# A change to a kernel

A Trainium2 kernel in Tile. Each change is traced through the code before it is run; then its result is given, and at the end why.

## The inputs

From the reference program:

~~~python
D_MODEL = 2048
BATCH = 1
SEQ = 512
DEPTH = 2
HEAD_DIM = 128
RET_HEADS = 6
RET_W = RET_HEADS * HEAD_DIM
RET_CHUNK = 128
DIFF_HEADS = 4
DIFF_QK = HEAD_DIM // 2
DIFF_W = DIFF_HEADS * HEAD_DIM
Q_BLOCK = 128
LRU_W = 768
LRU_BLOCKS = 8
LRU_BW = LRU_W // LRU_BLOCKS
CONV_W = 4
LRU_C = 8.0
D_MIX = RET_W + DIFF_W + LRU_W
SPLIT_SIZES = (RET_W, RET_W, RET_W, RET_W,
               DIFF_W, DIFF_W, DIFF_W, DIFF_W,
               LRU_W, LRU_W)
D_IN = sum(SPLIT_SIZES)
ROPE_THETA = 10000.0
EPS = 1e-6
kernel_name = "hybrid_retention_diffattn_rglru_block"
_drawn_inputs = setup_inputs
def setup_inputs(seed: int = 0) -> dict:
    key = jax.random.key(seed)
    ks = jax.random.split(key, 20)
    f32 = jnp.float32
    x = jax.random.normal(ks[0], (BATCH, SEQ, D_MODEL), f32)
    positions = jnp.broadcast_to(jnp.arange(SEQ, dtype=jnp.int32), (BATCH, SEQ))
    pre_norm_g = 1.0 + 0.05 * jax.random.normal(ks[1], (DEPTH, D_MODEL), f32)
    w_in = jax.random.normal(ks[2], (DEPTH, D_MODEL, D_IN), f32) * (D_MODEL ** -0.5)
    diff_lambda_q1 = 0.1 * jax.random.normal(ks[3], (DEPTH, DIFF_QK), f32)
    diff_lambda_k1 = 0.1 * jax.random.normal(ks[4], (DEPTH, DIFF_QK), f32)
    diff_lambda_q2 = 0.1 * jax.random.normal(ks[5], (DEPTH, DIFF_QK), f32)
    diff_lambda_k2 = 0.1 * jax.random.normal(ks[6], (DEPTH, DIFF_QK), f32)
    diff_subln_g = 1.0 + 0.05 * jax.random.normal(ks[7], (DEPTH, HEAD_DIM), f32)
    lru_conv_w = jax.random.normal(ks[8], (DEPTH, CONV_W, LRU_W), f32) * (CONV_W ** -0.5)
    lru_conv_b = 0.01 * jax.random.normal(ks[9], (DEPTH, LRU_W), f32)
    lru_wa = jax.random.normal(ks[10], (DEPTH, LRU_BLOCKS, LRU_BW, LRU_BW), f32) * (LRU_BW ** -0.5)
    lru_ba = 0.01 * jax.random.normal(ks[11], (DEPTH, LRU_W), f32)
    lru_wx = jax.random.normal(ks[12], (DEPTH, LRU_BLOCKS, LRU_BW, LRU_BW), f32) * (LRU_BW ** -0.5)
    lru_bx = 0.01 * jax.random.normal(ks[13], (DEPTH, LRU_W), f32)
    u = jax.random.uniform(ks[14], (DEPTH, LRU_W), f32, minval=0.9, maxval=0.999)
    s = u ** (1.0 / LRU_C)
    lru_lambda = jnp.log(s) - jnp.log1p(-s)
    w_out = jax.random.normal(ks[15], (DEPTH, D_MIX, D_MODEL), f32) * (D_MIX ** -0.5)
    post_norm_g = 1.0 + 0.05 * jax.random.normal(ks[16], (DEPTH, D_MODEL), f32)
    return {"x": x, "positions": positions, "pre_norm_g": pre_norm_g, "w_in": w_in,
            "diff_lambda_q1": diff_lambda_q1, "diff_lambda_k1": diff_lambda_k1,
            "diff_lambda_q2": diff_lambda_q2, "diff_lambda_k2": diff_lambda_k2,
            "diff_subln_g": diff_subln_g, "lru_conv_w": lru_conv_w, "lru_conv_b": lru_conv_b,
            "lru_wa": lru_wa, "lru_ba": lru_ba, "lru_wx": lru_wx, "lru_bx": lru_bx,
            "lru_lambda": lru_lambda, "w_out": w_out, "post_norm_g": post_norm_g}
def setup_inputs(seed=0):
    import zlib
    import numpy as np
    out = dict(_drawn_inputs(seed))
    spreads = {}
    factors = {'lru_ba': 49.682, 'lru_bx': 29.224}
    for name, (base, spread) in spreads.items():
        noise = np.random.default_rng([zlib.crc32(name.encode()), seed]).standard_normal(out[name].shape)
        drawn = base * np.exp(spread * noise) if base else spread * noise
        out[name] = __import__('jax').numpy.asarray(drawn.astype(out[name].dtype))
    for name, factor in factors.items():
        out[name] = (out[name] * factor).astype(out[name].dtype)
    return out
~~~

## The kernel

This version passes the check below.

~~~python
import math
from collections import deque
from itertools import chain
from contextlib import ExitStack
from fractions import Fraction
import numpy as np
import concourse.bass as bass
import concourse.tile as tile
from concourse import mybir
from concourse._compat import with_exitstack
F32 = mybir.dt.float32
F32R = mybir.dt.float32r
I32 = mybir.dt.int32
BF16 = mybir.dt.bfloat16
AF = mybir.ActivationFunctionType
ALU = mybir.AluOpType
AX = mybir.AxisListType
PSUM = bass.MemoryType.PSUM
DRAM = bass.MemoryType.DRAM
P = 128
DM = 2048
S = 512
DEPTH = 2
NK = DM // P
NT = S // P
D_IN = 6656
D_MIX = 2048
RET_H = 6
DIFF_H = 4
LRU_W = 768
LRU_T = LRU_W // P
BW = 96
EPS = 1e-6
NU = 77
WBUFS = 3
NWARM = 12
C_RQ, C_RV, C_RG, C_DQ, C_DK, C_DV, C_DG, C_LX = 0, 1536, 2304, 3072, 3584, 4096, 4608, 5120
PP_G, PP_CW, PP_CB, PP_BA, PP_BX, PP_LAM, PP_SUB, PP_SB, PP_N = 0, 16, 40, 46, 52, 58, 64, 65, 69
CP_INV, CP_SGN, CP_KW, CP_KD, CP_G1, CP_G2, CP_N = 0, 1, 2, 8, 14, 20, 26
CM_ID, CM_RET, CM_DIFF, CM_N = 0, 128, 256, 768
_INV_RET = [
    1065353216, 1063071321, 1061099790, 1059396409, 1057924709, 1056341746, 1054144565, 1052246229,
    1050606087, 1049189025, 1047353397, 1045237791, 1043409929, 1041830679, 1040466226, 1038387316,
    1036350251, 1034590252, 1033069632, 1031712886, 1029442674, 1027481237, 1025786578, 1024322413,
    1022704600, 1020518671, 1018630055, 1016998312, 1015588504, 1013719326, 1011614550, 1009796049,
    1008224885, 1006867417, 1004756202, 1002729568, 1000978578, 999465745, 998072996, 995814407,
    993863012, 992177030, 990720361, 989067887, 986893149, 985014201, 983390812, 981988222,
    980085658, 977991660, 976182470, 974619350, 973268833, 971125476, 969109218, 967367195,
    965862107, 964433539, 962186513, 960245111, 958567761, 957118550, 955431585, 953267991,
]
_INV_DIFF = [
    1065353216, 1061157137, 1058010522, 1054337179, 1050798235, 1047712803, 1043732615, 1040747895,
    1036831949, 1033475085, 1030116802, 1026341397, 1023510243, 1019364175, 1016180025, 1012562930,
    1008981770, 1005959600, 1001931932, 998911607, 995049016, 991652109, 988353832, 984533390,
    981668463, 977573004, 974350870, 970790693, 967166816, 964208661, 960132947, 957076594,
]
def _pieces(scale, bits, count):
    rest = Fraction(62831853071795864769252867665590057683943387987502, 10 ** 49) * scale
    unit = Fraction(2) ** int(rest).bit_length()
    out = []
    for _ in range(count):
        unit /= 2 ** bits
        q = rest // unit * unit
        rest -= q
        out.append(float(q))
    return out
class Pass:
    def __init__(self, form, wsrc, kts, banks, act, evac, defer=False):
        self.form, self.wsrc, self.kts = form, wsrc, kts
        self.banks, self.act, self.evac, self.defer = banks, act, evac, defer
@with_exitstack
def tile_hybrid_trunk(ctx, tc, x, xt, pos, ppar, lamqk, w_in, gw, w_out, postg, cp, cm, out):
    nc = tc.nc
    V, A, G, T = nc.vector, nc.scalar, nc.gpsimd, nc.tensor
    ctx.enter_context(tc.manual_schedule(engines={mybir.EngineType.SP}))
    const = ctx.enter_context(tc.tile_pool(name="const", bufs=1))
    up = ctx.enter_context(tc.tile_pool(name="up", bufs=NU))
    wp = ctx.enter_context(tc.tile_pool(name="wp", bufs=WBUFS))
    tp = ctx.enter_context(tc.tile_pool(name="tp", bufs=8))
    pb = ctx.enter_context(tc.tile_pool(name="pb", bufs=4, space=PSUM))
    pm = ctx.enter_context(tc.tile_pool(name="pm", bufs=3, space=PSUM))
    pa = ctx.enter_context(tc.tile_pool(name="pa", bufs=1, space=PSUM))
    dp = ctx.enter_context(tc.tile_pool(name="dp", bufs=1, space=DRAM))
    uid = [0]
    def nm(s):
        uid[0] += 1
        return f"{s}_{uid[0]}"
    def U(s, dt=F32):
        return up.tile([P, S], dt, tag="u", name=nm(s))
    def tiny(s, n):
        t = tp.tile([P, 32], F32, tag="tiny", name=nm(s))
        return t[:, :n]
    def SM(s):
        return pm.tile([P, S], F32, tag="sm", name=nm(s))
    x2 = x.rearrange("b s d -> (b s) d")
    out2 = out.rearrange("b s d -> (b s) d")
    xs = dp.tile([S, DM], F32, name="xs")
    cmt = const.tile([P, CM_N], F32, name="cmt")
    cpt = const.tile([P, CP_N], F32, name="cpt")
    ident = cmt[:, CM_ID:CM_ID + P]
    mret = cmt[:, CM_RET:CM_RET + P]
    pp = []
    for l in range(DEPTH):
        pp.append(const.tile([P, PP_N], F32, name=f"pp{l}"))
    nc.scalar.dma_start(pp[0], ppar[0])
    nc.gpsimd.dma_start(cmt[:, :256], cm[:, :256])
    mhalf = const.tile([P, 8], F32, name="mhalf")
    G.memset(mhalf, -0.5)
    ones = const.tile([P, 1], F32, name="ones")
    G.memset(ones, 1.0)
    passes = []
    chunk_list = []
    chunk_tiles = {}
    loaded = [0]
    def load_chunk(i):
        p, c = chunk_list[i]
        raw = wp.tile([P, 2, S], F32, tag="raw", name=nm("raw"))
        hi = wp.tile([P, 2, S], F32R, tag="whi", name=nm("whi"))
        lo = wp.tile([P, 2, S], F32R, tag="wlo", name=nm("wlo"))
        src = p.wsrc[c].rearrange("p (k c) -> p k c", k=2)
        for a, b in (((0, 1), (1, 2)) if i == 0 else ((0, 2),)):
            if i == 0:
                load_xt(a)
            nc.sync.dma_start(raw[:, a:b, :], src[:, a:b, :])
            A.copy(hi[:, a:b, :], raw[:, a:b, :])
            V.tensor_tensor(lo[:, a:b, :], raw[:, a:b, :], hi[:, a:b, :], op=ALU.subtract)
        chunk_tiles[i] = (hi, lo)
    def ensure(i):
        while loaded[0] <= min(i, len(chunk_list) - 1):
            load_chunk(loaded[0])
            loaded[0] += 1
    side = deque()
    def pump(n=1):
        for _ in range(n):
            for g in list(side)[:2]:
                try:
                    next(g)
                except StopIteration:
                    side.remove(g)
    def drain():
        while side:
            pump()
    cbase = [0]
    def run_pass(p):
        nb = len(p.banks)
        ps = {b: pb.tile([P, S], F32, tag="big", name=nm("big")) for b in p.banks}
        nch = len(p.kts) // 2
        base = cbase[0]
        cbase[0] += nch
        cnt = {b: 0 for b in p.banks}
        total = len(p.kts) * 3
        def mm(c, b):
            hi, lo = chunk_tiles[base + c]
            for kk in range(2):
                ah, al = p.act[p.kts[2 * c + kk]]
                for wt, at in ((hi, ah), (hi, al), (lo, ah)):
                    if p.form == "A":
                        lhsT, rhs = wt[:, kk, b * P:(b + 1) * P], at
                    else:
                        lhsT, rhs = at[:, b * P:(b + 1) * P], wt[:, kk, :]
                    T.matmul(ps[b], lhsT=lhsT, rhs=rhs, start=(cnt[b] == 0), stop=(cnt[b] == total - 1))
                    cnt[b] += 1
            if cnt[b] == total:
                p.evac(b, ps[b])
        order = []
        rest = 0
        if p.defer:
            order += [(c, b) for c in range(2) for b in p.banks[:2]]
            order += [(c, b) for b in p.banks[2:] for c in range(2)]
            rest = 2
        tail = nch - (2 if nb == 4 else 3)
        for c in range(rest, tail):
            order += [(c, b) for b in p.banks]
        for b in p.banks:
            order += [(c, b) for c in range(tail, nch)]
        for n, (c, b) in enumerate(order):
            ensure(base + max(c, n // nb) + 2)
            mm(c, b)
            if n % 2 == 1:
                pump()
        for c in range(nch):
            del chunk_tiles[base + c]
    cos_r = const.tile([P, S], F32, name="cos_r")
    sin_r = const.tile([P, S], F32, name="sin_r")
    cos_d = const.tile([P, S], F32, name="cos_d")
    sin_d = const.tile([P, S], F32, name="sin_d")
    magic = 12582912.0
    def tables():
        pi_ = U("posi", I32)
        nc.gpsimd.dma_start(pi_, pos.rearrange("b s -> (b s)").partition_broadcast(P))
        nc.gpsimd.dma_start(cpt, cp)
        nc.gpsimd.dma_start(cmt[:, 256:], cm[:, 256:])
        nc.gpsimd.dma_start(pp[1], ppar[1])
        r = U("ang")
        V.tensor_copy(r, pi_)
        V.tensor_scalar(r, r, cpt[:, CP_INV:CP_INV + 1], None, op0=ALU.mult)
        yield
        tau = 2.0 * math.pi
        def turns(src, unit):
            k = U("turn")
            V.tensor_scalar(k, src, 1.0 / unit, magic, op0=ALU.mult, op1=ALU.add)
            V.tensor_scalar(k, k, -magic, None, op0=ALU.add)
            return k
        def take(k, piece):
            V.scalar_tensor_tensor(r, k, -piece, r, op0=ALU.mult, op1=ALU.add)
        pA = _pieces(32768, 10, 6)
        pB = _pieces(1, 8, 6)
        pC = _pieces(1, 16, 3)
        k1 = turns(r, tau * 32768)
        take(k1, pA[0])
        take(k1, pA[1])
        yield
        k2 = turns(r, tau)
        take(k2, pB[0])
        take(k2, pB[1])
        take(k1, pA[2])
        yield
        k3 = turns(r, tau)
        take(k3, pC[0])
        take(k2, pB[2])
        take(k1, pA[3])
        yield
        k4 = turns(r, tau)
        take(k4, pC[0])
        take(k4, pC[1])
        take(k3, pC[1])
        yield
        for k, q in ((k2, pB[3]), (k1, pA[4]), (k2, pB[4]), (k1, pA[5]), (k2, pB[5]), (k3, pC[2]), (k4, pC[2])):
            take(k, q)
        lim = 3.1415925
        V.tensor_scalar(r, r, lim, -lim, op0=ALU.min, op1=ALU.max)
        yield
        rc = U("rc")
        V.scalar_tensor_tensor(rc, r, -1.0, r, op0=ALU.mult, op1=ALU.max)
        V.tensor_scalar(rc, rc, -1.0, math.pi / 2, op0=ALU.mult, op1=ALU.add)
        yield
        A.activation(sin_r[0:64, :], r[0:64, :], AF.Sin)
        A.activation(sin_r[64:128, :], r[0:64, :], AF.Sin, scale=-1.0)
        A.activation(cos_r[0:64, :], rc[0:64, :], AF.Sin)
        A.activation(cos_r[64:128, :], rc[0:64, :], AF.Sin)
        yield
        sg = cpt[64:128, CP_SGN:CP_SGN + 1]
        A.activation(sin_d[0:64, :], r[64:128, :], AF.Sin, scale=sg)
        A.activation(sin_d[64:128, :], r[64:128, :], AF.Sin, scale=sg)
        A.activation(cos_d[0:64, :], rc[64:128, :], AF.Sin)
        A.activation(cos_d[64:128, :], rc[64:128, :], AF.Sin)
        yield
    ssx = const.tile([P, NT, 4], F32, name="ssx")
    ssy = const.tile([P, NT, 4], F32, name="ssy")
    rstd = const.tile([P, NT], F32, name="rstd")
    junk = const.tile([P, S], F32, name="junk")
    lamneg = const.tile([P, DEPTH], F32, name="lamneg")
    lruc = const.tile([P, DEPTH, LRU_T], F32, name="lruc")
    subg = const.tile([P, DEPTH], F32, name="subg")
    def rsqrt_mean(dst, src, n, w):
        t = tiny("ms", w)
        V.tensor_scalar(t, src, 1.0 / n, EPS, op0=ALU.mult, op1=ALU.add)
        G.tensor_tensor(dst, t, mhalf[:, :w], op=ALU.pow)
    def layer_params(l):
        lam_init = 0.8 - 0.6 * math.exp(-0.3 * l)
        lq = U("lq")
        nc.gpsimd.dma_start(lq[:, :256], lamqk[l].partition_broadcast(P))
        d = tiny("dots", 2)
        for j in range(2):
            V.tensor_tensor(lq[:, 256 + 64 * j:320 + 64 * j], lq[:, 128 * j:128 * j + 64],
                            lq[:, 128 * j + 64:128 * j + 128], op=ALU.mult)
            V.tensor_reduce(d[:, j:j + 1], lq[:, 256 + 64 * j:320 + 64 * j], op=ALU.add, axis=AX.X)
        yield
        two = tiny("two", 8)
        V.memset(two, 2.0)
        log2e = 1.4426950408889634
        V.tensor_scalar(d, d, log2e, None, op0=ALU.mult)
        e = tiny("e", 2)
        G.tensor_tensor(e, two[:, :2], d, op=ALU.pow)
        yield
        V.tensor_tensor(lamneg[:, l:l + 1], e[:, 1:2], e[:, 0:1], op=ALU.subtract)
        V.tensor_scalar(lamneg[:, l:l + 1], lamneg[:, l:l + 1], -lam_init, None, op0=ALU.add)
        V.tensor_scalar(subg[:, l:l + 1], pp[l][:, PP_SUB:PP_SUB + 1], 1.0 - lam_init, None, op0=ALU.mult)
        lam = pp[l][:, PP_LAM:PP_LAM + LRU_T]
        na = tiny("na", LRU_T)
        V.tensor_scalar(na, lam, -1.0, None, op0=ALU.mult)
        V.tensor_tensor(na, na, lam, op=ALU.min)
        V.tensor_scalar(na, na, log2e, None, op0=ALU.mult)
        u = tiny("u", LRU_T)
        G.tensor_tensor(u, two[:, :LRU_T], na, op=ALU.pow)
        yield
        den = tiny("den", LRU_T)
        V.tensor_scalar(den, u, 2.0, None, op0=ALU.add)
        V.reciprocal(den, den)
        V.tensor_tensor(u, u, den, op=ALU.mult)
        s2 = tiny("s2", LRU_T)
        V.tensor_tensor(s2, u, u, op=ALU.mult)
        acc = tiny("acc", LRU_T)
        V.tensor_scalar(acc, s2, 1.0 / 19, 1.0 / 17, op0=ALU.mult, op1=ALU.add)
        for n in (15, 13, 11, 9, 7, 5, 3, 1):
            V.tensor_tensor(acc, acc, s2, op=ALU.mult)
            V.tensor_scalar(acc, acc, 1.0 / n, None, op0=ALU.add)
        V.tensor_tensor(acc, acc, u, op=ALU.mult)
        mn = tiny("mn", LRU_T)
        V.tensor_scalar(mn, lam, 0.0, None, op0=ALU.min)
        V.scalar_tensor_tensor(acc, acc, -2.0, mn, op0=ALU.mult, op1=ALU.add)
        V.tensor_scalar(lruc[:, l, :], acc, 8.0, None, op0=ALU.mult)
        yield
    def layer_rstd(st):
        ss = tiny("ss", NT)
        V.tensor_reduce(ss, ssx, op=ALU.add, axis=AX.X)
        rsqrt_mean(rstd, ss, DM, NT)
        yield
        ps = SM("rsb")
        for tb in range(NT):
            rb = tp.tile([P, P], F32, tag="rb", name=nm("rb"), bufs=2)
            V.tensor_copy(rb, rstd[:, tb:tb + 1].to_broadcast([P, P]))
            T.transpose(ps[:, tb * P:(tb + 1) * P], rb, ident)
        st["rsb"] = U("rsb")
        V.tensor_copy(st["rsb"], ps)
        yield
    def rope(st, raw, dst, key, kind):
        t2 = U("rt2")
        if kind == "ret":
            V.tensor_tensor(t2[64:128, :], raw[0:64, :], sin_r[0:64, :], op=ALU.mult)
            V.tensor_tensor(t2[0:64, :], raw[64:128, :], sin_r[64:128, :], op=ALU.mult)
            G.tensor_tensor(raw, raw, cos_r, op=ALU.mult)
        else:
            for a, b in ((0, 32), (32, 0), (64, 96), (96, 64)):
                V.tensor_tensor(t2[b:b + 32, :], raw[a:a + 32, :], sin_d[a:a + 32, :], op=ALU.mult)
            G.tensor_tensor(raw, raw, cos_d, op=ALU.mult)
        G.tensor_tensor(raw, raw, t2, op=ALU.add)
        dst[key] = raw
        yield
    def evac_rope(st, ps, dst, key, kind):
        raw = U("qk")
        V.tensor_tensor(raw, ps, st["rsb"], op=ALU.mult)
        side.append(rope(st, raw, dst, key, kind))
    def diff_attention(l, st):
        dq, dk, dv = st["dq"], st["dk"], st["dv"]
        st["dod"] = {}
        units = [(i, h) for i in range(NT) for h in range(DIFF_H)]
        s0s, s1s, wts, accs, pws = {}, {}, {}, {}, {}
        def stage_a(i, h):
            n = (i + 1) * P
            if h == 0:
                s0s[i] = tiny("s0", 4)
                s1s[i] = tiny("s1", 4)
            mx = tiny("mx", 2)
            prob = []
            sc = []
            for c in range(2):
                ps = SM("sc")
                sc.append(ps)
                T.matmul(ps[:, :n], lhsT=dq[h][c * 64:(c + 1) * 64, i * P:(i + 1) * P],
                         rhs=dk[h][c * 64:(c + 1) * 64, :n], start=True, stop=True)
            for c in range(2):
                V.tensor_tensor_reduce(out=sc[c][:, :n], in0=sc[c][:, :n],
                                       in1=cmt[:, CM_DIFF + S - n:CM_DIFF + S], scale=1.0, scalar=-3e38,
                                       op0=ALU.add, op1=ALU.max, accum_out=mx[:, c:c + 1])
            V.tensor_scalar(mx, mx, -0.125, None, op0=ALU.mult)
            for c, sums in ((0, s0s[i]), (1, s1s[i])):
                p = U("pr")
                A.activation(p[:, :n], sc[c][:, :n], AF.Exp, bias=mx[:, c:c + 1], scale=0.125,
                             accum_out=sums[:, h:h + 1])
                prob.append(p)
            cc = tiny("cc", 1)
            V.reciprocal(cc, s1s[i][:, h:h + 1])
            V.scalar_tensor_tensor(cc, cc, lamneg[:, l:l + 1], s0s[i][:, h:h + 1], op0=ALU.mult, op1=ALU.mult)
            V.scalar_tensor_tensor(prob[0][:, :n], prob[1][:, :n], cc, prob[0][:, :n], op0=ALU.mult, op1=ALU.add)
            pws[i, h] = prob[0]
        def stage_b(i, h):
            n = (i + 1) * P
            w = pws.pop((i, h))
            ps = SM("wT")
            for kb in range(i + 1):
                T.transpose(ps[:, kb * P:(kb + 1) * P], w[:, kb * P:(kb + 1) * P], ident)
            wt = U("wT")
            A.copy(wt[:, :n], ps[:, :n])
            wts[i, h] = wt
        def stage_c(i, h):
            if h == 0:
                accs[i] = pa.tile([P, S], F32, tag="acc", name=nm("acc"))
            wt = wts.pop((i, h))
            for kb in range(i + 1):
                T.matmul(accs[i][:, h * P:(h + 1) * P], lhsT=wt[:, kb * P:(kb + 1) * P],
                         rhs=dv[kb][:, h * P:(h + 1) * P], start=(kb == 0), stop=(kb == i))
            if h == DIFF_H - 1:
                o = U("dod")
                V.tensor_copy(o, accs[i])
                sq = U("dsq")
                A.activation(sq, accs[i], AF.Square)
                ss = tiny("dss", 4)
                V.tensor_reduce(ss, sq.rearrange("p (h e) -> p h e", h=DIFF_H), op=ALU.add, axis=AX.X)
                r0 = tiny("r0", 4)
                V.reciprocal(r0, s0s[i])
                V.tensor_tensor(ss, ss, r0, op=ALU.mult)
                V.tensor_tensor(ss, ss, r0, op=ALU.mult)
                f = tiny("df", 4)
                rsqrt_mean(f, ss, P, 4)
                V.tensor_tensor(f, f, r0, op=ALU.mult)
                o3 = o.rearrange("p (h e) -> p h e", h=DIFF_H)
                V.tensor_tensor(o3, o3, f[:, :, None].to_broadcast([P, DIFF_H, P]), op=ALU.mult)
                st["dod"][i] = o
        for n in range(len(units) + 2):
            if n < len(units):
                stage_a(*units[n])
            if 0 <= n - 1 < len(units):
                stage_b(*units[n - 1])
            if 0 <= n - 2 < len(units):
                stage_c(*units[n - 2])
            yield
            if units[min(n, 15)][0] >= 2:
                yield
    def evac_dv(st):
        def f(tb, ps):
            t = U("dv")
            A.activation(t, ps, AF.Identity, scale=rstd[:, tb:tb + 1])
            st["dv"][tb] = t
        return f
    def silu_gate(ps, tb, width, name):
        s = U(name)
        A.activation(s[:, :width], ps, AF.Sigmoid, scale=rstd[:, tb:tb + 1])
        return s
    def evac_dg(st):
        def f(tb, ps):
            s = silu_gate(ps, tb, S, "dgs")
            V.scalar_tensor_tensor(s, ps, rstd[:, tb:tb + 1], s, op0=ALU.mult, op1=ALU.mult)
            st["dg"][tb] = s
        return f
    def diff_final(l, st):
        for tb in range(NT):
            V.tensor_tensor(st["dod"][tb], st["dod"][tb], st["dg"][tb], op=ALU.mult)
        yield
        for h in range(DIFF_H):
            ps = SM("dT")
            for tb in range(NT):
                T.transpose(ps[:, tb * P:(tb + 1) * P], st["dod"][tb][:, h * P:(h + 1) * P], ident)
            hi, lo = U("mhi", F32R), U("mlo", F32R)
            A.activation(hi, ps, AF.Identity, scale=subg[:, l:l + 1])
            V.scalar_tensor_tensor(lo, ps, subg[:, l:l + 1], hi, op0=ALU.mult, op1=ALU.subtract)
            st["mix"][6 + h] = (hi, lo)
            yield
    def lru_half(l, st, hf):
        pr = pp[l]
        wts = []
        for g in range(2):
            raw, hi, lo = U("gwr"), U("gwh", F32R), U("gwl", F32R)
            nw = 4 * BW
            nc.gpsimd.dma_start(raw[:BW, :nw], gw[l, hf, g])
            A.copy(hi[:BW, :nw], raw[:BW, :nw])
            V.tensor_tensor(lo[:BW, :nw], raw[:BW, :nw], hi[:BW, :nw], op=ALU.subtract)
            wts.append((hi, lo))
        yield
        xc, xh, xl = [], [], []
        x4h, x4l = U("x4h", F32R), U("x4l", F32R)
        for j in range(3):
            t = 3 * hf + j
            lx = st["lx"][t]
            cw = [pr[:, PP_CW + 4 * t + q:PP_CW + 4 * t + q + 1] for q in range(4)]
            c = U("xc")
            V.tensor_scalar(c, lx, cw[3], pr[:, PP_CB + t:PP_CB + t + 1], op0=ALU.mult, op1=ALU.add)
            for q in (2, 1, 0):
                d = 3 - q
                V.scalar_tensor_tensor(c[:, d:], lx[:, :S - d], cw[q], c[:, d:], op0=ALU.mult, op1=ALU.add)
            h = U("xh", F32R)
            A.copy(h, c)
            A.copy(x4h[32 * j:32 * j + 32, :], c[BW:P, :])
            lo = U("xl", F32R)
            V.tensor_tensor(lo[:BW, :], c[:BW, :], h[:BW, :], op=ALU.subtract)
            V.tensor_tensor(x4l[32 * j:32 * j + 32, :], c[BW:P, :], h[BW:P, :], op=ALU.subtract)
            xc.append(c), xh.append(h), xl.append(lo)
            yield
        xh.append(x4h), xl.append(x4l)
        gates = [[U("gt") for _ in range(3)] for _ in range(2)]
        for g in range(2):
            wh, wl = wts[g]
            for b in range(4):
                ps = SM("gate")
                cols = slice(b * BW, (b + 1) * BW)
                for n, (wt, at) in enumerate(((wh, xh[b]), (wh, xl[b]), (wl, xh[b]))):
                    T.matmul(ps[:BW, :], lhsT=wt[:BW, cols], rhs=at[:BW, :], start=(n == 0), stop=(n == 2))
                if b < 3:
                    bcol = (PP_BA, PP_BX)[g] + 3 * hf + b
                    A.activation(gates[g][b][:BW, :], ps[:BW, :], AF.Sigmoid, bias=pr[:BW, bcol:bcol + 1])
                else:
                    bcol = PP_SB + 2 * g + hf
                    for j in range(3):
                        A.activation(gates[g][j][BW:P, :], ps[32 * j:32 * j + 32, :], AF.Sigmoid,
                                     bias=pr[32 * j:32 * j + 32, bcol:bcol + 1])
                yield
        for j in range(3):
            G.tensor_tensor(gates[1][j], gates[1][j], xc[j], op=ALU.mult)
        nms, as_ = [], []
        for j in range(3):
            t = 3 * hf + j
            c = lruc[:, l, t:t + 1]
            a = U("la")
            A.activation(a, gates[0][j], AF.Exp, scale=c)
            th = U("lt")
            A.activation(th, gates[0][j], AF.Tanh, scale=c)
            a2 = gates[0][j]
            G.tensor_tensor(a2, a, a, op=ALU.mult)
            V.scalar_tensor_tensor(a2, a2, 1.0, th, op0=ALU.add, op1=ALU.mult)
            nms.append(a2), as_.append(a)
            yield
        for j in range(3):
            t = 3 * hf + j
            A.activation(nms[j], nms[j], AF.Sqrt, scale=-1.0)
            V.tensor_tensor(nms[j], nms[j], gates[1][j], op=ALU.mult)
            h = U("lh")
            V.tensor_tensor_scan(h, as_[j], nms[j], 0.0, op0=ALU.mult, op1=ALU.add)
            st["lh"][t] = h
            yield
    def evac_lx(st, ps, t):
        o = U("lx")
        V.tensor_tensor(o, ps, st["rsb"], op=ALU.mult)
        st["lx"][t] = o
    def evac_lg(st, ps, t):
        o = U("lg")
        V.tensor_tensor(o, ps, st["rsb"], op=ALU.mult)
        s = U("lgs")
        A.activation(s, o, AF.Sigmoid)
        G.tensor_tensor(s, s, o, op=ALU.mult)
        st["lg"][t] = s
    def lru_final(st):
        for t in range(LRU_T):
            m = st["lh"][t]
            V.tensor_tensor(m, m, st["lg"][t], op=ALU.mult)
            hi, lo = U("mhi", F32R), U("mlo", F32R)
            A.copy(hi, m)
            V.tensor_tensor(lo, m, hi, op=ALU.subtract)
            st["mix"][10 + t] = (hi, lo)
            yield
    def ret_head(l, st, h):
        q, k, v = st["rq"][h], st["rk"][h], st["rv"][h]
        ps = SM("rs")
        for n in range(NT):
            T.matmul(ps[:, n * P:(n + 1) * P], lhsT=k[:, n * P:(n + 1) * P], rhs=q[:, n * P:(n + 1) * P],
                     start=True, stop=True)
        pk = SM("rk")
        for n in range(NT - 1):
            T.transpose(pk[:, n * P:(n + 1) * P], k[:, n * P:(n + 1) * P], ident)
        sT = U("sT")
        V.scalar_tensor_tensor(sT.rearrange("p (n i) -> p n i", n=NT), ps.rearrange("p (n i) -> p n i", n=NT),
                               cpt[:, CP_KW + h:CP_KW + h + 1], mret[:, None, :].to_broadcast([P, NT, P]),
                               op0=ALU.mult, op1=ALU.mult)
        kn = U("kn")
        A.activation(kn[:, :384], pk[:, :384], AF.Identity, scale=cpt[:, CP_KD + h:CP_KD + h + 1])
        yield
        pv = SM("kv")
        for n in range(NT - 1):
            T.matmul(pv[:, n * P:(n + 1) * P], lhsT=kn[:, n * P:(n + 1) * P], rhs=v[:, n * P:(n + 1) * P],
                     start=True, stop=True)
        dec = math.exp(P * math.log1p(-(2.0 ** (-5 - h))))
        sst = U("rst")
        V.tensor_copy(sst[:, :P], pv[:, :P])
        for n in (1, 2):
            V.scalar_tensor_tensor(sst[:, n * P:(n + 1) * P], sst[:, (n - 1) * P:n * P], dec,
                                   pv[:, n * P:(n + 1) * P], op0=ALU.mult, op1=ALU.add)
        yield
        po = SM("ro")
        for n in range(NT):
            T.matmul(po[:, n * P:(n + 1) * P], lhsT=sT[:, n * P:(n + 1) * P], rhs=v[:, n * P:(n + 1) * P],
                     start=True, stop=(n == 0))
            if n:
                T.matmul(po[:, n * P:(n + 1) * P], lhsT=q[:, n * P:(n + 1) * P],
                         rhs=sst[:, (n - 1) * P:n * P], start=False, stop=True)
        sq = U("rsq")
        A.activation(sq, po, AF.Square)
        ss = tiny("rss", 4)
        V.tensor_reduce(ss, sq.rearrange("p (n e) -> p n e", n=NT), op=ALU.add, axis=AX.X)
        V.tensor_scalar(ss, ss, cpt[:, CP_G2 + h:CP_G2 + h + 1], EPS, op0=ALU.mult, op1=ALU.add)
        f = tiny("rf", 4)
        G.tensor_tensor(f, ss, mhalf[:, :4], op=ALU.pow)
        V.tensor_scalar(f, f, cpt[:, CP_G1 + h:CP_G1 + h + 1], None, op0=ALU.mult)
        o = U("ro")
        V.tensor_tensor(o.rearrange("p (n e) -> p n e", n=NT), po.rearrange("p (n e) -> p n e", n=NT),
                        f[:, :, None].to_broadcast([P, NT, P]), op=ALU.mult)
        st["ro"][h] = o
        del st["rq"][h], st["rk"][h], st["rv"][h]
        yield
    def ret_all(l, st, heads):
        for h in heads:
            yield from ret_head(l, st, h)
    def ret_final(st, heads):
        for h in heads:
            o = st["ro"].pop(h)
            G.tensor_tensor(o, o, st["rg"][h], op=ALU.mult)
            ps = SM("rT")
            for tb in range(NT):
                T.transpose(ps[:, tb * P:(tb + 1) * P], o[:, tb * P:(tb + 1) * P], ident)
            hi, lo = U("mhi", F32R), U("mlo", F32R)
            A.copy(hi, ps)
            V.tensor_tensor(lo, ps, hi, op=ALU.subtract)
            st["mix"][h] = (hi, lo)
            yield
    def evac_rvg(st, items):
        def f(tb, ps):
            gl = [j for j, (kind, h) in enumerate(items) if kind == "g"]
            if gl:
                g0, g1 = gl[0] * P, (gl[-1] + 1) * P
                s = silu_gate(ps[:, g0:g1], tb, g1 - g0, "rgs")
            for j, (kind, h) in enumerate(items):
                d = st["rv" if kind == "v" else "rg"]
                if h not in d:
                    d[h] = U("r" + kind)
                dst = d[h][:, tb * P:(tb + 1) * P]
                src = ps[:, j * P:(j + 1) * P]
                if kind == "v":
                    if j % 2:
                        A.activation(dst, src, AF.Identity, scale=rstd[:, tb:tb + 1])
                    else:
                        V.tensor_scalar(dst, src, rstd[:, tb:tb + 1], None, op0=ALU.mult)
                else:
                    V.scalar_tensor_tensor(dst, src, rstd[:, tb:tb + 1], s[:, j * P - g0:(j + 1) * P - g0],
                                           op0=ALU.mult, op1=ALU.mult)
        return f
    def load_x(l, st):
        src = x2 if l == 0 else xs
        for tb in range(NT):
            for n in range(4):
                t = U("xr")
                nc.sync.dma_start(t, src[tb * P:(tb + 1) * P, n * S:(n + 1) * S])
                st["xr"][tb, n] = t
                if n % 2:
                    yield
    def evac_y(l, st, n):
        def f(tb, ps):
            y = U("y")
            A.activation(junk, ps, AF.Square, accum_out=ssy[:, tb, n:n + 1])
            st["y"][tb, n] = y
            if n == 3:
                ss = tiny("sy", 1)
                V.tensor_reduce(ss, ssy[:, tb, :], op=ALU.add, axis=AX.X)
                st["ry"][tb] = tiny("ry", 1)
                rsqrt_mean(st["ry"][tb], ss, DM, 1)
            V.tensor_tensor(y, ps, st["pg"][n], op=ALU.mult)
            if n == 3 and l == DEPTH - 1:
                for q in range(4):
                    finish(l, st, tb, q)
            elif n == 3:
                if tb % 2:
                    for q in range(4):
                        for t in (tb - 1, tb):
                            finish(l, st, t, q)
                    if l < DEPTH - 1:
                        for q in range(4):
                            for t in (tb - 1, tb):
                                A.activation(junk, st["y"][t, q], AF.Square, accum_out=ssx[:, t, q:q + 1])
        return f
    def finish(l, st, tb, n):
        last = l == DEPTH - 1
        rs, y, xr = st["ry"][tb], st["y"][tb, n], st["xr"].pop((tb, n))
        if last and n == 3:
            A.activation(y, y, AF.Identity, scale=rs)
            G.tensor_tensor(y, y, xr, op=ALU.add)
        else:
            V.scalar_tensor_tensor(y, y, rs, xr, op0=ALU.mult, op1=ALU.add)
        dst = out2 if last else xs
        eng = nc.sync if last and tb >= 2 else nc.gpsimd
        eng.dma_start(dst[tb * P:(tb + 1) * P, n * S:(n + 1) * S], y)
        if not last:
            hn = st["next"]["h"]
            ps = SM("hT")
            for j in range(4):
                T.transpose(ps[:, j * P:(j + 1) * P], y[:, j * P:(j + 1) * P], ident)
            for j in range(4):
                k = 4 * n + j
                if k not in hn:
                    hn[k] = (U("hhi", F32R), U("hlo", F32R))
                hi, lo = (t[:, tb * P:(tb + 1) * P] for t in hn[k])
                g = pp[l + 1][:, PP_G + k:PP_G + k + 1]
                A.activation(hi, ps[:, j * P:(j + 1) * P], AF.Identity, scale=g)
                V.scalar_tensor_tensor(lo, ps[:, j * P:(j + 1) * P], g, hi, op0=ALU.mult, op1=ALU.subtract)
    def new_state():
        return {k: {} for k in ("h", "dq", "dk", "dv", "dg", "lx", "lg", "lh", "rq", "rk", "rv", "rg", "ro",
                                "mix", "y", "ry", "xr", "pg")}
    states = [new_state() for _ in range(DEPTH)]
    for l in range(DEPTH - 1):
        states[l]["next"] = states[l + 1]
    allk = list(range(NK))
    outk = list(range(10, 16)) + list(range(0, 10))
    layer_passes = []
    for l in range(DEPTH):
        st = states[l]
        W = w_in[l]
        tbs = list(range(NT))
        def A_(c0, evac):
            return Pass("A", W[c0 // S], allk, tbs, st["h"], evac)
        def B_(c0, evac, defer=False):
            return Pass("B", W[c0 // S], allk, tbs, st["h"], evac, defer)
        def ev_rq(st, base):
            def f(b, ps):
                i = base + b
                evac_rope(st, ps, st["rq"] if i < 6 else st["rk"], i % 6, "ret")
            return f
        def ev_l(st, base):
            def f(b, ps):
                i = base + b
                if i < 6:
                    evac_lx(st, ps, i)
                else:
                    evac_lg(st, ps, i - 6)
            return f
        seq = [
            (B_(C_DV, evac_dv(st), l > 0), []),
            (A_(C_DQ, lambda b, ps, st=st: evac_rope(st, ps, st["dq"], b, "diff")), []),
            (A_(C_DK, lambda b, ps, st=st: evac_rope(st, ps, st["dk"], b, "diff")),
             [lambda st=st, l=l: diff_attention(l, st)]),
            (A_(C_LX, ev_l(st, 0)), [lambda st=st, l=l: lru_half(l, st, 0)]),
            (A_(C_LX + 512, ev_l(st, 4)), [lambda st=st, l=l: lru_half(l, st, 1)]),
            (A_(C_LX + 1024, ev_l(st, 8)), [lambda st=st: lru_final(st)]),
            (A_(C_RQ, ev_rq(st, 0)), []),
            (A_(C_RQ + 512, ev_rq(st, 4)), []),
            (A_(C_RQ + 1024, ev_rq(st, 8)), []),
            (B_(C_RV, evac_rvg(st, [("v", 0), ("v", 1), ("v", 2), ("v", 3)])),
             [lambda st=st, l=l: ret_all(l, st, range(4))]),
            (B_(C_RV + 512, evac_rvg(st, [("v", 4), ("v", 5), ("g", 0), ("g", 1)])),
             [lambda st=st, l=l: ret_all(l, st, (4, 5))]),
            (B_(C_RV + 1024, evac_rvg(st, [("g", 2), ("g", 3), ("g", 4), ("g", 5)])),
             [lambda st=st: ret_final(st, range(6))]),
            (B_(C_DG, evac_dg(st)), [lambda st=st, l=l: diff_final(l, st)]),
        ]
        WO = w_out[l]
        for n in range(4):
            groups = [tbs] if n < 3 else [[0, 1], [2, 3]]
            for g in groups:
                seq.append((Pass("B", WO[n], outk, g, st["mix"], evac_y(l, st, n)), []))
        layer_passes.append(seq)
        for p, _ in seq:
            passes.append(p)
            for c in range(len(p.kts) // 2):
                chunk_list.append((p, c))
    st = states[0]
    xts = {}
    def load_xt(k):
        xts[k] = U("xT")
        nc.sync.dma_start(xts[k], xt[k * P:(k + 1) * P, :])
    def start_h(k):
        hi, lo = U("hhi", F32R), U("hlo", F32R)
        g = pp[0][:, PP_G + k:PP_G + k + 1]
        A.activation(hi, xts[k], AF.Identity, scale=g)
        V.scalar_tensor_tensor(lo, xts[k], g, hi, op0=ALU.mult, op1=ALU.subtract)
        st["h"][k] = (hi, lo)
    def start_norm():
        acc = U("xsq")
        for k in range(NK):
            sq = acc if k == 0 else U("xs2")
            A.activation(sq, xts[k], AF.Square)
            if k:
                V.tensor_tensor(acc, acc, sq, op=ALU.add)
            if k % 2:
                yield
        yield
        ps = SM("ssx")
        for tb in range(NT):
            T.matmul(ps[:, tb:tb + 1], lhsT=acc[:, tb * P:(tb + 1) * P], rhs=ones, start=True, stop=True)
        V.tensor_copy(ssx[:, :, 0], ps[:, :NT])
        V.memset(ssx[:, :, 1:], 0.0)
        yield from layer_rstd(st)
    warm = const.tile([P, S], BF16, name="warm")
    G.memset(warm, 0.0)
    wps = SM("warm")
    for n in range(NWARM):
        T.matmul(wps, lhsT=warm[:, :P], rhs=warm, start=(n == 0), stop=(n == NWARM - 1))
    V.tensor_copy(junk[:, :1], wps[:, :1])
    for k in range(NK):
        if k % 2 == 0 and k < 6:
            ensure(k // 2)
        if k > 1:
            load_xt(k)
        start_h(k)
    for l in range(DEPTH):
        st = states[l]
        if l == 0:
            side.append(chain(start_norm(), tables(), layer_params(0), layer_params(1)))
        else:
            side.append(layer_rstd(st))
        for i, (p, tasks) in enumerate(layer_passes[l]):
            if i == 13:
                drain()
            if i in (13, 14, 15, 16):
                n = i - 13
                st["pg"][n] = U("pg")
                nc.gpsimd.dma_start(st["pg"][n], postg[l, n * S:(n + 1) * S].partition_broadcast(P))
            if i == 15:
                side.append(load_x(l, st))
            run_pass(p)
            for t in tasks:
                side.append(t())
def _constants():
    f32 = np.float32
    idx = np.arange(P, dtype=np.float64)
    lg = np.log1p(-np.power(2.0, -5.0 - np.arange(RET_H)))
    cp = np.zeros((P, CP_N), f32)
    cp[:64, CP_INV] = np.array(_INV_RET, np.uint32).view(f32)
    cp[64:96, CP_INV] = np.array(_INV_DIFF, np.uint32).view(f32)
    cp[96:128, CP_INV] = np.array(_INV_DIFF, np.uint32).view(f32)
    cp[:, CP_SGN] = np.where(np.arange(P) >= 96, -1.0, 1.0)
    sc = P ** -0.5
    cp[:, CP_KW:CP_KW + 6] = np.exp(-(idx[:, None] + 1.0) * lg[None, :]) * sc
    cp[:, CP_KD:CP_KD + 6] = np.exp((P - 1.0 - idx[:, None]) * lg[None, :]) * sc
    cp[:, CP_G1:CP_G1 + 6] = np.exp((idx[:, None] + 1.0) * lg[None, :])
    cp[:, CP_G2:CP_G2 + 6] = np.exp(2.0 * (idx[:, None] + 1.0) * lg[None, :]) / P
    cm = np.zeros((P, CM_N), f32)
    cm[:, CM_ID:CM_ID + P] = np.eye(P)
    i = np.arange(P)
    cm[:, CM_RET:CM_RET + P] = (i[None, :] >= i[:, None])
    cm[:, CM_DIFF + 384:CM_DIFF + 512] = np.where(i[None, :] <= i[:, None], 0.0, -1e30)
    return cp, cm
def _lru_order():
    order = []
    for hf in range(2):
        for j in range(3):
            order += range((4 * hf + j) * BW, (4 * hf + j + 1) * BW)
            order += range((4 * hf + 3) * BW + 32 * j, (4 * hf + 3) * BW + 32 * j + 32)
    return np.array(order)
def _param_block(inp, lru):
    f32 = np.float32
    pp = np.zeros((DEPTH, P, PP_N), f32)
    pp[:, :, PP_G:PP_G + NK] = np.asarray(inp["pre_norm_g"]).reshape(DEPTH, NK, P).transpose(0, 2, 1)
    cw = np.asarray(inp["lru_conv_w"])[:, :, lru].reshape(DEPTH, 4, LRU_T, P)
    pp[:, :, PP_CW:PP_CW + 24] = cw.transpose(0, 3, 2, 1).reshape(DEPTH, P, 24)
    for col, name in ((PP_CB, "lru_conv_b"), (PP_BA, "lru_ba"), (PP_BX, "lru_bx"), (PP_LAM, "lru_lambda")):
        v = np.asarray(inp[name])[:, lru]
        pp[:, :, col:col + LRU_T] = v.reshape(DEPTH, LRU_T, P).transpose(0, 2, 1)
    pp[:, :, PP_SUB] = np.asarray(inp["diff_subln_g"])
    for g, name in enumerate(("lru_ba", "lru_bx")):
        for hf in range(2):
            pp[:, :BW, PP_SB + 2 * g + hf] = np.asarray(inp[name])[:, (4 * hf + 3) * BW:(4 * hf + 4) * BW]
    return pp
def _gate_blocks(inp):
    w = np.stack([np.asarray(inp["lru_wa"]), np.asarray(inp["lru_wx"])], axis=1)
    w = w.reshape(DEPTH, 2, 2, 4, BW, BW)
    return w.transpose(0, 2, 1, 4, 3, 5).reshape(DEPTH, 2, 2, BW, 4 * BW)
def _chunks(w):
    d, r, c = w.shape
    w = w.reshape(d, r // (2 * P), 2, P, c // S, S)
    return w.transpose(0, 4, 1, 3, 2, 5).reshape(d, c // S, r // (2 * P), P, 2 * S)
def kernel(**inputs):
    import concourse.bacc as _bacc
    from concourse.bass_utils import run_bass_kernel_spmd as _run
    cp, cm = _constants()
    lru = _lru_order()
    x = np.asarray(inputs["x"])
    w_in, w_out = np.asarray(inputs["w_in"]), np.asarray(inputs["w_out"])
    cols = np.concatenate([np.arange(C_LX), C_LX + lru, C_LX + LRU_W + lru])
    rows = np.concatenate([D_MIX - LRU_W + lru, np.arange(D_MIX - LRU_W)])
    lam = np.concatenate([np.asarray(inputs[f"diff_lambda_{n}"]) for n in ("q1", "k1", "q2", "k2")], axis=1)
    arrays = {
        "in_x": x,
        "in_xt": x[0].T,
        "in_pos": np.asarray(inputs["positions"]),
        "in_ppar": _param_block(inputs, lru),
        "in_lamqk": lam,
        "in_w_in": _chunks(w_in[:, :, cols]),
        "in_gw": _gate_blocks(inputs),
        "in_w_out": _chunks(w_out[:, rows, :]),
        "in_postg": np.asarray(inputs["post_norm_g"]),
        "in_cp": cp,
        "in_cm": cm,
    }
    arrays = {k: np.ascontiguousarray(v) for k, v in arrays.items()}
    nc = _bacc.Bacc("TRN2", target_bir_lowering=False, num_devices=1)
    args = [nc.dram_tensor(k, v.shape, mybir.dt.from_np(v.dtype), kind="ExternalInput").ap()
            for k, v in arrays.items()]
    args.append(nc.dram_tensor("out_0", (1, S, DM), F32, kind="ExternalOutput").ap())
    with tile.TileContext(nc) as tc:
        tile_hybrid_trunk(tc, *args)
    r = _run(nc, [arrays], core_ids=[0])
    return r.results[0]["out_0"]
~~~

## The check

Each version is built for the chip and then run in the instruction-level simulator with its race detector on. The run must end, and the outputs must be finite and agree with the reference within bounds. A version can fail by a data race, a semaphore race, a deadlock, NaN or inf, wrong values, a read of memory that it has not written, or a refusal by the build. The simulator fills memory that was never written with NaN and refuses most reads of bytes that still belong to an earlier tile. Tile gives a tile its slot at its first write; tiles of one tag take their slots in the order in which the code first writes them, while other ready work may be reordered; a deadlock over slots is found when the kernel is built. The race detector takes semaphore waits and drains, with what follows from them, as order. Queue order serves between TensorE's matmuls and transposes, except in the row-tile case below; on another engine it does not order a compute instruction's write after an earlier compute instruction's read, whatever the distance. It also counts as data races, when nothing orders them, two engines on one PSUM bank and 32-partition quadrant, reads included; two matmuls from different row tiles of one tiling mode into one bank and quadrant; and two Pool instructions in which different Q7 cores both read or both write the same 16 partitions, the cores being counted from each operand's start partition. A wait on an engine's compute instruction covers its earlier compute instructions. Most reads of SBUF or PSUM bytes last written under another tensor's name are refused, padding included.

## Change 1, to the kernel above

~~~diff
--- before.py
+++ after.py
@@ -33,7 +33,8 @@
 EPS = 1e-6
 NU = 77
 WBUFS = 3
-NWARM = 12
+NWARM = 8
+XLEAD = {0: 0, 1: 1, 2: 2, 4: 3, 5: 4, 6: 5}
 C_RQ, C_RV, C_RG, C_DQ, C_DK, C_DV, C_DG, C_LX = 0, 1536, 2304, 3072, 3584, 4096, 4608, 5120
 PP_G, PP_CW, PP_CB, PP_BA, PP_BX, PP_LAM, PP_SUB, PP_SB, PP_N = 0, 16, 40, 46, 52, 58, 64, 65, 69
 CP_INV, CP_SGN, CP_KW, CP_KD, CP_G1, CP_G2, CP_N = 0, 1, 2, 8, 14, 20, 26
@@ -103,11 +104,11 @@
     for l in range(DEPTH):
         pp.append(const.tile([P, PP_N], F32, name=f"pp{l}"))
     nc.scalar.dma_start(pp[0], ppar[0])
-    nc.gpsimd.dma_start(cmt[:, :256], cm[:, :256])
     mhalf = const.tile([P, 8], F32, name="mhalf")
     G.memset(mhalf, -0.5)
     ones = const.tile([P, 1], F32, name="ones")
     G.memset(ones, 1.0)
+    A.activation(ones, ones, AF.Identity)
     passes = []
     chunk_list = []
     chunk_tiles = {}
@@ -189,7 +190,6 @@
         pi_ = U("posi", I32)
         nc.gpsimd.dma_start(pi_, pos.rearrange("b s -> (b s)").partition_broadcast(P))
         nc.gpsimd.dma_start(cpt, cp)
-        nc.gpsimd.dma_start(cmt[:, 256:], cm[:, 256:])
         nc.gpsimd.dma_start(pp[1], ppar[1])
         r = U("ang")
         V.tensor_copy(r, pi_)
@@ -739,6 +739,7 @@
         V.scalar_tensor_tensor(lo, xts[k], g, hi, op0=ALU.mult, op1=ALU.subtract)
         st["h"][k] = (hi, lo)
     def start_norm():
+        nc.gpsimd.dma_start(cmt, cm)
         acc = U("xsq")
         for k in range(NK):
             sq = acc if k == 0 else U("xs2")
@@ -761,8 +762,8 @@
         T.matmul(wps, lhsT=warm[:, :P], rhs=warm, start=(n == 0), stop=(n == NWARM - 1))
     V.tensor_copy(junk[:, :1], wps[:, :1])
     for k in range(NK):
-        if k % 2 == 0 and k < 6:
-            ensure(k // 2)
+        if k % 2 == 0 and k // 2 in XLEAD:
+            ensure(XLEAD[k // 2])
         if k > 1:
             load_xt(k)
         start_h(k)
~~~

### Trace

1. Hunks in order.
- `NWARM` 12 to 8: the bf16 group into `wps` (pool `pm`, tag `sm`).
- New table `XLEAD`.
- The early DMA `cmt[:, :256]` is removed.
- New `A.activation(ones, ones, AF.Identity)`: SBUF, [128, 1] fp32, in place.
- The DMA `cmt[:, 256:]` in `tables` is removed.
- `start_norm` opens with `nc.gpsimd.dma_start(cmt, cm)`, all 768 columns.
- The prologue's `ensure` calls follow `XLEAD`: pool `wp` (tags `raw`, `whi`, `wlo`, `WBUFS = 3`) and the SP queue.

2. Warm-up. n runs 0..7, with `start=(n == 0)` and `stop` at n = 7. Both follow the constant, and only `junk[:, :1]` receives the result.

3. `ones`. `G.memset(ones, 1.0)` writes it first. The activation reads and rewrites the same tile under the same name, so Tile tracks both dependencies. SBUF is legal for ScalarE, and Identity of 1.0 is 1.0. Its ScalarE neighbours are the `pp[0]` DMA and `A.copy(hi...)` of chunk 0. Neither feeds the memset, so no cycle forms. The reader `rhs=ones` is traced later.

4. `cmt`: is any read traced before the new write?
- At l = 0, `side` holds only the chain, so the first `pump()` (n = 1 of pass 0) runs the DMA line.
- `ident` is first read in `layer_rstd`, at the end of `start_norm`.
- `mret` is read in `ret_head`, and `CM_DIFF` in `stage_a` after pass 2.
- The prologue and `evac_dv` do not read `cmt`.
- Shapes are [128, 768] fp32 on both sides. No `yield` was added or removed, so the pump counts stand.
- The removed DMAs carried no waits except on their own data, which the new DMA now supplies.

5. Prologue by hand.
- k=0: `ensure(0)` loads chunk 0 with xT0 and xT1.
- k=2: chunk 1. k=4: chunk 2. k=6: key 3 is absent, so no call.
- k=8: `ensure(3)`. k=10: `ensure(4)`. k=12: `ensure(5)`. k=14: key 7 is absent.
- The passing code stopped at chunk 2. Six chunks are now traced before any pass matmul, against 3 slots per tag.
- SP order, fixed by `manual_schedule(engines={SP})`: xT0, raw0a, xT1, raw0b, raw1, xT2, xT3, raw2, xT4..xT7, raw3, xT8, xT9, raw4, xT10, xT11, raw5, xT12..xT15.

6. Can chunk 3 get its slots?
- raw3 needs raw0's slot. That frees after `A.copy(hi...)` and the subtract of chunk 0, which need no matmul.
- hi3 and lo3 need chunk 0 released, meaning `mm(0, b)` for b = 0..3.
- Pass 0 is `B_(C_DV, ..., l > 0)`, so defer is False, nch = 8 and tail = 6. The order starts (0,0)..(0,3), then (1,0).
- Those matmuls read `h[0]`, `h[1]` and chunk 0, all earlier on SP than raw3.
- The matmuls are traced after `A.copy(hi3)`, but they sit on TensorE and depend on nothing behind that copy. Even with ScalarE blocked at hi3, `start_h(0)` and `start_h(1)` precede it.

7. Chunks 4 and 5, and the SP queue.
- raw4 needs raw1's slot, and raw5 needs raw2's. Both free after their early splits.
- hi4 needs `mm(1, *)` on `h[2]` and `h[3]`. hi5 needs `mm(2, *)` on `h[4]` and `h[5]`. All are traced before k=8.
- No prologue DMA on SP therefore waits on TensorE.
- In pass 0, `ensure(base + max(c, n // nb) + 2)` does nothing until n = 16, c = 4, which loads chunk 6. n = 20 loads chunk 7.
- raw6 needs raw3 released, so hi3, so `mm(0, *)`. hi6 needs `mm(3, *)` on hi3, `h[6]` and `h[7]`, traced at n = 12..15.
- raw6 follows xT15 on SP, so no xT load is stuck behind it.
- Each wait points to a lower chunk. First writes per tag run 0, 1, 2, 3, ... in code order.

8. Slots elsewhere.
- Tag `u`: 16 xT plus 32 h tiles make 48 of 77, as before. No pool grows.
- Pool `pb`: pass 0 takes its 4 banks at first write with none held.
- Side work in `start_norm` (`Square` of xT on ScalarE, adds on VectorE) is traced after hi5 and lo5. TensorE's `mm(0..2, *)` does not depend on it. Its own matmuls into `SM("ssx")` come at the tenth pump, n = 19, past `mm(3, *)`.

9. Indices and values. `chunk_tiles[base + c]` holds keys 0..5 before pass 0 and deletes 0..7 after it. `loaded` stops any double load. The arithmetic is unchanged apart from the identity on `ones`.

10. Weighing. No read precedes its write, and no operand is illegal. The riskiest new access is `A.copy(hi...)` for chunks 3 to 5, which takes a `whi` slot that later-traced matmuls must free. `start_h(k)` for k = 0..5 closes it, since those calls are traced and fed before `ensure(3)` at k=8. The remaining possibility is a slot deadlock from the builder's scheduling, which the printed lines do not show. The version should pass.

Verdict before the run: it passes the check (chance of passing: 82 in 100).

### Result

The version passed the check.

## Why change 1 passed

A near version read memory that it had not written, or went out of bounds:

~~~text
RuntimeError: Attempt to read data for sbuf tensor cmt_81 (id: 6) accessed memory that's uninitialized
~~~

From that version to this one:

~~~diff
--- before.py
+++ after.py
@@ -191,5 +191,4 @@
         nc.gpsimd.dma_start(pi_, pos.rearrange("b s -> (b s)").partition_broadcast(P))
         nc.gpsimd.dma_start(cpt, cp)
-        nc.gpsimd.dma_start(cmt, cm)
         nc.gpsimd.dma_start(pp[1], ppar[1])
         r = U("ang")
@@ -741,4 +740,5 @@
         st["h"][k] = (hi, lo)
     def start_norm():
+        nc.gpsimd.dma_start(cmt, cm)
         acc = U("xsq")
         for k in range(NK):
~~~

The change holds because the single load of `cmt` is traced before every read of it. The rule comes from the code and the check: Tile orders a read after the writes traced before it, and the simulator refuses most reads of unwritten bytes, this one of `ident` among them.

Layer 0's side work runs as `chain(start_norm(), tables(), layer_params(0), layer_params(1))`. `start_norm` ends with `yield from layer_rstd(st)`, which contains `T.transpose(ps[:, tb * P:(tb + 1) * P], rb, ident)`, and `ident` is `cmt[:, CM_ID:CM_ID + P]`. In the kernel before the change, the early `cmt[:, :256]` DMA covered that read. The change removes it, so the protecting line is now `nc.gpsimd.dma_start(cmt, cm)` at the top of `start_norm`, traced at the first `pump()`.

The near version has that DMA in `tables`, which the chain enters only after `start_norm` is exhausted. The transpose is then traced before any write of `cmt` and has no write of `cmt` to wait for. The message names the tensor: "sbuf tensor cmt_81 (id: 6) accessed memory that's uninitialized". It names no instruction; the four transposes of that loop are the only reads of `cmt` traced before the DMA in `tables`.

The other risk, six weight chunks against `WBUFS = 3`, holds because `whi` slots 0..2 are freed by matmuls on `h[0]`..`h[5]`, whose `start_h` calls are all traced before `ensure(3)` at k = 8 (the matmuls themselves are traced later, in pass 0).

On a chip. No chip run of this version is shown, and a pass in the simulator leaves that open.

The trace in hindsight. Step 4 decided it: it placed the new DMA at the first `pump()` and the first `ident` read in `layer_rstd`. Step 10 ranked the `whi` slots as the riskiest access; the near version shows that the placement of the `cmt` load is what breaks.

Step 4's "The removed DMAs carried no waits except on their own data" is not settled for `cmt[:, 256:]`: the earlier kernel traced it in `tables`, after the `ident` transposes, which read other columns of the same tile, and the printed lines do not show whether it waited on them; nothing depends on this.

Step 10's doubt about a slot deadlock rested on unseen scheduling; the build and the finished run settle it.

To carry over. When a constant's load moves into one of several chained generators, find the first traced read of every view of that tile (here `ident`) and check that the load is traced before it, following the chain's order and each `yield from`.
